# Two-layer block: delta rule, attention, HGRN, pooling, MLP and norms

A Trainium2 kernel in Tile, and a series of changes to it. Each change is traced through the code, then its result is given.

The kernel runs two residual layers over 1024 tokens of width 1024, held feature-major in two halves of 512 columns. Large projections split each fp32 operand into a high and a low F32R part, mostly with `split`, and `acc` sums three products per 128-row block, over up to eight blocks, into one PSUM tile. Python generators interleave the work: `proj` yields after each tile, `tick` advances the tasks in `beside`, and `weave` mixes recurrence or attention lanes with projection fills. Most weights pass through the `wr`, `wh` and `wl` slots, the residual `hh` occupies tags `x`, `y0` to `y2` and `z`, and scratch lives in `pd` and `pt`. Tile orders all of this by the accesses in code order and by the slots of each tag.

## The inputs

The reference program's inputs, by name, type and shape:

~~~text
x: float32 [1, 1024, 1024]
p: float32 [1, 1, 1024, 256]
norm_mix: float32 [1, 1024]
w_in: float32 [1, 1024, 2824]
conv_w: float32 [1, 4, 1536]
a_log: float32 [1, 4]
dt_bias: float32 [1, 4]
dn_norm: float32 [1, 128]
sinks: float32 [1, 8]
w_o: float32 [1, 1024, 1024]
norm_mlp: float32 [1, 1024]
w_up: float32 [1, 1024, 4096]
w_down: float32 [1, 4096, 1024]
norm_ple: float32 [1, 1024]
w_ple_gate: float32 [1, 1024, 1024]
w_ple_proj: float32 [1, 256, 1024]
norm_final: float32 [1024]
norm_mix_g_2: float32 [1, 1024]
w_in_2: float32 [1, 1024, 3328]
pool_w_2: float32 [1, 4, 64, 64]
pool_scale_2: float32 [1, 256]
hgrn_lb_logits_2: float32 [1, 768]
hgrn_norm_g_2: float32 [1, 768]
w_out_2: float32 [1, 1024, 1024]
norm_mlp_g_2: float32 [1, 1024]
w_up_2: float32 [1, 1024, 4096]
w_down_2: float32 [1, 4096, 1024]
final_norm_g_2: float32 [1024]
~~~

## The kernel

This version passes the check below. Parts that the changes do not touch are left out, as marked.

~~~python
import numpy as np
from contextlib import ExitStack
import concourse.bass as bass
import concourse.tile as tile
from concourse import mybir
from concourse._compat import with_exitstack
F32 = mybir.dt.float32
F32R = mybir.dt.float32r
I32 = mybir.dt.int32
ACTF = mybir.ActivationFunctionType
ALU = mybir.AluOpType
AX = mybir.AxisListType
S = 1024
D = 1024
KD = D // 128
H = 512
NC = S // 128
COLS = {}
_n = 0
for _name, _w in [
    ("norm_mix", 8), ("norm_mlp", 8), ("norm_ple", 8), ("norm_final", 8), ("norm_mix_2", 8),
    ("norm_mlp_2", 8), ("final_2", 8), ("conv", 48), ("dn_norm", 1), ("hgrn_g", 6), ("lb", 6),
    ("pool_scale", 2), ("a_log", 4), ("dt_bias", 4), ("sinks", 8), ("pool_inv", 2),
]:
    COLS[_name] = (_n, _n + _w)
    _n += _w
NSMALL = _n
CC = {}
_n = 0
for _name, _w in [
    ("ident", 128), ("perm", 128), ("triu", 128), ("slow", 128), ("masks", 5 * 64),
    ("amask", 256), ("sel", 8), ("pool_first", 32),
]:
    CC[_name] = (_n, _n + _w)
    _n += _w
NCONST, NFIRST = _n, 256
TAPS = None
BK = {}
@with_exitstack
def block_kernel(ctx: ExitStack, tc: tile.TileContext, A):
    nc = tc.nc
    V, SC, G, PE = nc.vector, nc.scalar, nc.gpsimd, nc.tensor
    const = ctx.enter_context(tc.tile_pool(name="const", bufs=1))
    pt = ctx.enter_context(tc.tile_pool(name="pt", bufs=2))
    pw = ctx.enter_context(tc.tile_pool(name="pw", bufs=3))
    pu = ctx.enter_context(tc.tile_pool(name="pu", bufs=32))
    ph = ctx.enter_context(tc.tile_pool(name="ph", bufs=1))
    pd = ctx.enter_context(tc.tile_pool(name="pd", bufs=1))
    psm = ctx.enter_context(tc.tile_pool(name="psm", bufs=2, space=bass.MemoryType.PSUM))
    psx = ctx.enter_context(tc.tile_pool(name="psx", bufs=2, space=bass.MemoryType.PSUM))
    dram = ctx.enter_context(tc.tile_pool(name="dram", bufs=1, space=bass.MemoryType.DRAM))
    def tl(pool, tag, bufs, w=H, dt=F32):
        return pool.tile([128, w], dt, tag=tag, name=tag, bufs=bufs)
    def tt(tag):
        return tl(pt, tag, TBUFS[tag])
    def ty(i):
        return tl(ph, f"y{i}", NY[i])
    def tz():
        return tl(ph, "z", NZ)
    def tx():
        return tl(ph, "x", NX, H + 3)
    def td(role, lane, dt=F32):
        return tl(pd, f"{role}{lane}", 2 if role == "tmp" else 1, dt=dt)
    turn = [0, 0, 0]
    def nxt(i, n):
        turn[i] = (turn[i] + 1) % n
        return turn[i]
    def tr(dt=F32):
        i = nxt(0, 24)
        return td(ROLES[i // 3], i % 3, dt)
    def th(h, k):
        i = HTAGS[h][k]
        return tx()[:, 0:H] if i == "x" else tz() if i == "z" else ty(int(i))
    def tu():
        return pu.tile([128, H], F32R, tag="u", name="u")
    def mmps():
        return psm.tile([128, H], F32, tag="m", name="m")
    def axps(lane=None):
        lane = nxt(1, 3) if lane is None else lane
        return psx.tile([128, H], F32, tag=f"x{lane}", name=f"x{lane}")
    def sm(w, tag):
        return tl(pt, tag, 3, w)
    def tap(name, t):
        if TAPS is not None and name in TAPS:
            nc.sync.dma_start(out=TAPS[name], in_=t)
    smalls = const.tile([128, NSMALL], F32, name="smalls")
    nc.scalar.dma_start(out=smalls, in_=A["smalls"])
    consts = [const.tile([128, n], F32, name=f"consts{i}") for i, n in enumerate((NFIRST, NCONST - NFIRST))]
    def small(name, i=0, n=1):
        a = COLS[name][0] + i
        return smalls[:, a:a + n]
    def cst(name):
        a, b = CC[name]
        return consts[0][:, a:b] if b <= NFIRST else consts[1][:, a - NFIRST:b - NFIRST]
    ident, triu, slow = cst("ident"), cst("triu"), cst("slow")
    ones = const.tile([128, 128], F32, name="ones")
    V.memset(ones, 1.0)
    def mask(l):
        a = cst("masks")[:, l * 64:(l + 1) * 64].rearrange("p (n b) -> p n b", b=1 << l)
        return a.unsqueeze(1).to_broadcast([128, 4, 64 >> l, 1 << l])
    def b4(ap, n=4):
        return ap.unsqueeze(1).to_broadcast([128, n, 128])
    def g4(t, n=4):
        return t.rearrange("p (a b) -> p a b", a=n)
    def col4(ap3):
        return ap3.to_broadcast([128, ap3.shape[1], 128])
    def odd(t, l, n=1):
        if n == 1:
            return t.rearrange("p (n x b) -> p n x b", x=2, b=1 << l)[:, :, 1]
        return t.rearrange("p (c n x b) -> p c n x b", c=n, x=2, b=1 << l)[:, :, :, 1]
    def half4(t, l):
        return t[:, 0:256].rearrange("p (c n b) -> p c n b", c=4, b=1 << l)
    def hs(h):
        return slice(h * H, (h + 1) * H)
    def cs(c):
        return slice(c * 128, (c + 1) * 128)
    def split(src, hi, lo, eng=V):
        SC.copy(hi, src)
        eng.tensor_tensor(lo, src, hi.bitcast(F32), ALU.subtract)
    early = []
    def load_w(src, queue=nc.sync, parts=1):
        if early and queue is nc.sync:
            return early.pop(0)
        n = src.shape[-1]
        raw, hi, lo = [tl(pw, t, b, 1024, dt)[:, :n] for t, b, dt in (("wr", 2, F32), ("wh", 3, F32R), ("wl", 3, F32R))]
        for i in range(parts):
            s = slice(i * n // parts, (i + 1) * n // parts)
            queue.dma_start(out=raw[:, s], in_=src[:, s])
            split(raw[:, s], hi[:, s], lo[:, s])
        return hi, lo
    def acc(ps, w, off, x):
        whi, wlo = w
        for k, (xh, xl) in enumerate(x):
            s = slice(off + k * 128, off + (k + 1) * 128)
            PE.matmul(ps, whi[:, s], xh, start=(k == 0), stop=False)
            PE.matmul(ps, whi[:, s], xl, start=False, stop=False)
            PE.matmul(ps, wlo[:, s], xh, start=False, stop=(k == len(x) - 1))
    def rsqrt(v, r, a):
        V.tensor_scalar(r.bitcast(I32), v.bitcast(I32), 1, None, ALU.arith_shift_right)
        V.tensor_scalar(r.bitcast(I32), r.bitcast(I32), -1.0, float(0x5F3759DF), ALU.mult, ALU.add)
        for _ in range(3):
            V.tensor_tensor(a, r, r, ALU.mult)
            V.scalar_tensor_tensor(a, v, -0.5, a, ALU.mult, ALU.mult)
            V.scalar_tensor_tensor(r, a, 1.5, r, ALU.add, ALU.mult)
        return r
    def rms(x, eps, r=None):
        a = tt("ac")
        SC.activation(a, x[0], ACTF.Square)
        for k in range(1, KD):
            sq = tt("sq")
            if r is not None and k % 2:
                G.tensor_tensor(sq, x[k], x[k], ALU.mult)
            else:
                SC.activation(sq, x[k], ACTF.Square)
            V.tensor_tensor(a, a, sq, ALU.add)
        yield
        ps = axps()
        for c in range(4):
            PE.matmul(ps[:, c:c + 1], a[:, cs(c)], ones[:, 0:1], start=True, stop=True)
        v, r, w = sm(4, "v4"), sm(4, "r4") if r is None else r, sm(4, "a4")
        V.tensor_scalar(v, ps[:, 0:4], 1.0 / D, eps, ALU.mult, ALU.add)
        rsqrt(v, r, w)
        return (yield from spread(r))
    def spread(r):
        d = tt("ac")
        V.tensor_tensor(g4(d), b4(ident), col4(r.unsqueeze(2)), ALU.mult)
        yield
        ps = axps()
        PE.matmul(ps, ones, d, start=True, stop=True)
        return ps
    def scaled(x, g, r):
        u = []
        for k in range(KD):
            f = tt("f")
            V.scalar_tensor_tensor(f, x[k], g[:, k:k + 1], r, ALU.mult, ALU.mult)
            hi, lo = tu(), tu()
            split(f, hi, lo, G if k % 2 else V)
            u.append((hi, lo))
        return u
    def normed(x, g, eps):
        return scaled(x, g, (yield from rms(x, eps)))
    def proj(u, srcs, evac, halves=(0, 1), head=0, tail=0, between=None, per=1):
        n = len(srcs)
        two = lambda a, b: [range(i, min(i + 2, b)) for i in range(a, b, 2)]
        steps = [(g, (h,)) for h in halves for g in two(0, head)]
        steps += [(g, halves) for g in two(head, n - tail)]
        steps += [(g, (h,)) for h in halves for g in two(n - tail, n)]
        for g, hv in steps:
            ws = [load_w(srcs[i]) for i in g]
            for h in hv:
                for i, w in zip(g, ws):
                    for m in range(per):
                        ps = mmps()
                        acc(ps, w, m * len(u[h]) * 128, u[h])
                        evac(i * per + m, h, ps)
                        tick()
                        yield
                if between is not None and h == 0 and g[-1] == n - 1:
                    between()
    def run(*tasks):
        for t in tasks:
            for _ in t:
                pass
    def value(task):
        while True:
            try:
                next(task)
            except StopIteration as e:
                return e.value
    beside = []
    def tick():
        for t in beside[:]:
            if next(t, "end") == "end":
                beside.remove(t)
    def aside(task):
        next(task)
        beside.append(task)
# ... lines 218 to 234 left out
    def mix_new(name):
        return {"d": dram.tile([D, S], F32, name=name), "u": {}, "done": set()}
    def mix_out(mix, i, h, f, direct):
        mix["done"].add((h, i))
        if direct:
            hi, lo = tu(), tu()
            split(f, hi, lo)
            mix["u"][h, i] = (hi, lo)
        else:
            nc.sync.dma_start(out=mix["d"][cs(i), hs(h)], in_=f)
    def mix_in(mix, h, rows):
        x = []
        for i in rows:
            if (h, i) not in mix["u"]:
                f = tt("f")
                nc.sync.dma_start(out=f, in_=mix["d"][cs(i), hs(h)])
                hi, lo = tu(), tu()
                split(f, hi, lo)
                mix["u"][h, i] = (hi, lo)
            x.append(mix["u"][h, i])
        return x
    def mixed(mix, h, rows):
        while not all((h, i) in mix["done"] for i in rows):
            yield
    def out_first(mix, rows, W, per, src, dst, *halves):
        n = [0]
        def ev(i, h, ps):
            n[0] += 1
            f = tt(("sq", "ac")[n[0] % 2])
            nc.sync.dma_start(out=f, in_=src[cs(i), hs(h)])
            V.tensor_tensor(f, ps, f, ALU.add)
            nc.sync.dma_start(out=dst[cs(i), hs(h)], in_=f)
# ... lines 267 to 270 left out
        yield from proj(x, W, ev, halves, per=per)
    def out_last(mix, rows, W, per, src, h):
        def ev(i, h, ps):
            x = th(h, i)
            nc.sync.dma_start(out=x, in_=src[cs(i), hs(h)])
            V.tensor_tensor(x, ps, x, ALU.add)
            hh[h][i] = x
        yield from mixed(mix, h, rows)
        yield from proj({h: mix_in(mix, h, rows)}, W, ev, (h,), per=per)
    def head_out(lane, new, o, eps, gcol, gate, mix, i, h, direct, row=None):
        sq = new()
        SC.activation(sq, o, ACTF.Square)
# ... lines 283 to 299 left out
    class Parts(list):
        def __init__(self, f):
            self.f, self.task = f, [None, None]
        def __call__(self):
            def go(h):
                self.append((yield from self.f(h)))
            h = self.task.index(None)
            self.task[h] = go(h)
            aside(self.task[h])
        def __getitem__(self, h):
            if len(self) <= h:
                run(*self.task[:h + 1])
            return list.__getitem__(self, h)
    def norm(gname, eps):
        return Parts(lambda h: normed(hh[h], small(gname, 0, KD), eps))
    xs, hm = dram.tile([D, S], F32, name="xs"), dram.tile([D, S], F32, name="hm")
    hh = [[None] * KD, [None] * KD]
    mix = mix_new("mix1")
    xx, xg, u, Rs = [[], []], [[], []], [None, None], [None, None]
    r8 = const.tile([128, NC], F32, name="r8")
    def start(h):
        for k in range(KD):
            t = th(h, k)
            nc.sync.dma_start(out=t, in_=A["xT"][cs(k), hs(h)])
            xx[h].append(t)
            if h == 0 and k == EK:
                early.append(load_w(A["w_in"][17]))
        for k in range(KD):
            hi, lo, g = tu(), tu(), small("norm_mix", k)
            SC.activation(hi, xx[h][k], ACTF.Copy, scale=g)
            V.scalar_tensor_tensor(lo, xx[h][k], g, hi.bitcast(F32), ALU.mult, ALU.subtract)
            xg[h].append((hi, lo))
        Rs[h] = td("b", 1 + h)
        SC.copy(Rs[h], value(rms(xx[h], 1e-6, r8[:, 4 * h:4 * h + 4])))
    w = load_w(A["w_in"][16], nc.scalar, EP)
    nc.scalar.dma_start(out=consts[0], in_=A["consts"][:, 0:NFIRST])
    start(0)
    early.insert(0, w)
    nc.scalar.dma_start(out=consts[1], in_=A["consts"][:, NFIRST:])
    ba = const.tile([128, 64], F32, name="ba")
    ba3 = ba.rearrange("p (c x) -> p c x", c=NC)
    wba = const.tile([128, 128], F32R, name="wba")
    w3 = wba.rearrange("p (k c) -> p k c", k=KD)
    rawba = td("tmp", 2)[:, 0:64]
    nc.scalar.dma_start(out=rawba, in_=A["w_ba"])
    r3 = rawba.rearrange("p (k c) -> p k c", k=KD)
    SC.copy(w3[:, :, 0:8], r3)
    V.tensor_tensor(w3[:, :, 8:16], r3, w3[:, :, 0:8].bitcast(F32), ALU.subtract)
    def gates_in(h):
        ps = mmps()
        for k in range(KD):
            for i in range(2):
                PE.matmul(ps[0:16, :], w3[:, k], xg[h][k][i], start=(k == 0 and i == 0), stop=(k == KD - 1 and i == 1))
        baF = td("tmp", h)
        SC.copy(baF[0:16, :], ps[0:16, :])
        baT = axps()
        for c in range(4):
            PE.matmul(baT[:, c * 8:c * 8 + 8], baF[0:16, cs(c)], cst("sel")[0:16, :], start=True, stop=True)
        V.tensor_tensor(
            ba3[:, 4 * h:4 * h + 4], baT[:, 0:32].rearrange("p (c x) -> p c x", c=4),
            r8[:, 4 * h:4 * h + 4].unsqueeze(2).to_broadcast([128, 4, 8]), ALU.mult,
        )
    def attn_in():
# ... lines 363 to 365 left out
        def rope_in(h):
            for t, n in ((cosT, "cos"), (sinT, "sin")):
                nc.scalar.dma_start(out=t[h], in_=A[n][:, hs(h)])
                G.tensor_tensor(t[h], t[h], Rs[h], ALU.mult)
        def ev(i, h, ps):
            x = td("tmp", nxt(2, 3))
            SC.activation(x, ps, ACTF.Copy, scale=0.125 if i < 4 else 1.0)
            pp = axps()
            d = dst[i][h]
            if i < 5:
                PE.matmul(pp, cst("perm"), x, start=True, stop=True)
                t = tt("r")
                V.tensor_tensor(t, pp, sinT[h], ALU.mult)
                G.tensor_tensor(x, x, cosT[h], ALU.mult)
                G.tensor_tensor(d, x, t, ALU.add)
            else:
                for c in range(4):
                    PE.transpose(pp[:, cs(c)], x[:, cs(c)], ident)
                V.tensor_tensor(g4(d), g4(pp), col4(r8[:, 4 * h:4 * h + 4].unsqueeze(2)), ALU.mult)
        rope_in(0)
        t = proj(xg, [A["w_in"][16 + i] for i in range(6)], ev, head=6)
        for i in range(XB):
            next(t)
# ... lines 389 to 392 left out
        gates_in(0)
        u[0] = scaled(xx[0], small("norm_mix", 0, KD), Rs[0])
        run(t)
        gates_in(1)
        u[1] = scaled(xx[1], small("norm_mix", 0, KD), Rs[1])
        return dst[:4], dst[4], dst[5]
    qkv = attn_in()
    def c3(name, w=32):
        t = const.tile([128, w], F32, name=name)
        return t, t.rearrange("p (c x) -> p c x", x=4)
    beta, beta3 = c3("beta")
    gg, gg3 = c3("gg")
    neg, neg3 = c3("neg")
    dec, dec3 = c3("dec", 96)
    tmp, tmp3 = c3("tmp")
    SC.activation(beta3, ba3[:, :, 0:4], ACTF.Sigmoid)
    xa, xa3, zz, z2 = dec[:, 0:32], dec3[:, 0:8], gg, neg
    V.tensor_tensor(xa3, ba3[:, :, 4:8], small("dt_bias", 0, 4).unsqueeze(1).to_broadcast([128, NC, 4]), ALU.add)
    ea = const.tile([128, 4], F32, name="ea")
    SC.activation(ea, small("a_log", 0, 4), ACTF.Exp)
    SC.activation(tmp, xa, ACTF.Abs)
    SC.activation(tmp, tmp, ACTF.Exp, scale=-1.0)
    V.tensor_scalar(zz, tmp, 2.0, None, ALU.add)
    V.reciprocal(zz, zz)
    V.tensor_tensor(zz, zz, tmp, ALU.mult)
    V.tensor_tensor(z2, zz, zz, ALU.mult)
    V.tensor_scalar(tmp, z2, 1.0 / 17, 1.0 / 15, ALU.mult, ALU.add)
    for i in (13, 11, 9, 7, 5, 3, 1):
        V.tensor_tensor(tmp, tmp, z2, ALU.mult)
        V.tensor_scalar(tmp, tmp, 1.0 / i, None, ALU.add)
    V.scalar_tensor_tensor(tmp, tmp, 2.0, zz, ALU.mult, ALU.mult)
    V.scalar_tensor_tensor(tmp, xa, 0.0, tmp, ALU.max, ALU.add)
    V.tensor_tensor(gg3, tmp3, ea.unsqueeze(1).to_broadcast([128, NC, 4]), ALU.mult)
    V.tensor_scalar(gg, gg, -1.0, None, ALU.mult)
    ps = axps()
    PE.matmul(ps[:, 0:32], triu, gg, start=True, stop=True)
    PE.matmul(ps[:, 32:64], slow, gg, start=True, stop=True)
    PE.matmul(ps[:, 64:96], ones, gg, start=True, stop=True)
    SC.activation(dec, ps[:, 0:96], ACTF.Exp)
    eG3, ekd3, dl3 = dec3[:, 0:8], dec3[:, 8:16], dec3[:, 16:24]
    V.tensor_scalar(neg, dec[:, 0:32], -1.0, None, ALU.mult)
    tap("gg", gg)
    tap("beta", beta)
    def attn(lane, qr, kr, vT, n, kv):
        blocks = [n] if n == 0 else [n - 1, n]
        nb = len(blocks)
        w = nb * 128
        r = slice(kv * 64, kv * 64 + 64)
        am = cst("amask")[:, 256 - w:256].unsqueeze(1).to_broadcast([128, 2, w])
        po = axps(lane)
        for jj in range(2):
            ps = axps(lane)
            p3 = ps[:, :2 * w].rearrange("p (j k) -> p j k", j=2)
            for i in range(2):
                q = qr[2 * jj + i][n // 4][r, cs(n % 4)]
                if n % 4 == 0:
                    for b, m in enumerate(blocks):
                        PE.matmul(p3[:, i, cs(b)], q, kr[m // 4][r, cs(m % 4)], start=True, stop=True)
                else:
                    PE.matmul(p3[:, i], q, kr[n // 4][r, (n % 4 - 1) * 128:(n % 4 + 1) * 128], start=True, stop=True)
            e = td("ab"[jj], lane)
            e3 = e[:, :2 * w].rearrange("p (j k) -> p j k", j=2)
            V.tensor_tensor(e3, p3, am, ALU.add)
# ... lines 456 to 488 left out
    tails = const.tile([128, 36], F32, name="tails")
# ... lines 490 to 493 left out
        def ev(i, h, ps):
            if i == 3:
                SC.activation(z, ps, ACTF.Sigmoid)
                V.tensor_tensor(z, ps, z, ALU.mult)
                return
            x = tx()
            tail = tails[:, (j * 3 + i) * 3:(j * 3 + i) * 3 + 3]
            SC.copy(x[:, 3:], ps)
            G.tensor_copy(x[:, 0:3], tail)
            if h == 0:
                G.tensor_copy(tail, x[:, H:])
            cw = lambda tp: small("conv", (i * 4 + j) * 4 + tp)
            t = ty(i)
            SC.activation(t, x[:, 3:], ACTF.Copy, scale=cw(3))
            for s in (1, 2, 3):
                V.scalar_tensor_tensor(t, x[:, 3 - s:3 - s + H], cw(3 - s), t, ALU.mult, ALU.add)
            r = tt("r")
            SC.activation(r, t, ACTF.Sigmoid)
            G.tensor_tensor(t, t, r, ALU.mult)
            y.append(t)
        return (y, z), proj(u, [A["w_in"][4 * j + i] for i in range(4)], ev, (h,))
    states = {}
    def delta(lane, j, h, y, z):
# ... lines 517 to 549 left out
        U = td("b", lane)
# ... lines 551 to 554 left out
        for c in range(4):
            PE.matmul(ps[:, cs(c)], kF[:, cs(c)], qF[:, cs(c)], start=True, stop=True)
        aT = td("e", lane)
        V.tensor_tensor(aT, ps, dT, ALU.mult)
        yield
        ps = axps(lane)
        for c in range(4):
            PE.transpose(ps[:, cs(c)], U[:, cs(c)], ident)
        L = td("c", lane)
        SC.copy(L, ps)
        X = td("d", lane)
        Y = td("a", lane)
        G.tensor_copy(g4(X), b4(ident))
        V.tensor_tensor(half4(Y, 0), odd(U, 0, 4), mask(0), ALU.mult)
        V.tensor_tensor(odd(X, 0, 4), odd(X, 0, 4), half4(Y, 0), ALU.subtract)
        yield
        for l in range(1, 5):
            py = axps(lane)
            for c in range(4):
                PE.matmul(py[:, c * 64:c * 64 + 64], L[:, cs(c)], odd(X[:, cs(c)], l), start=True, stop=True)
            Y, T = td("a", lane), td("b", lane)
            V.transpose(T, X)
            V.tensor_tensor(half4(Y, l), half4(py, l), mask(l), ALU.mult)
            yield
            pz = axps(lane)
            for c in range(4):
                PE.matmul(pz[:, c * 64:c * 64 + 64], T[:, cs(c)], Y[:, c * 64:c * 64 + 64], start=True, stop=True)
            V.tensor_tensor(odd(X, l, 4), odd(X, l, 4), half4(pz, l), ALU.subtract)
            yield
        for l in range(5, 7):
            b = 1 << l
            at = [(slice(i, i + b), slice(i + b, i + 2 * b)) for i in range(0, 128, 2 * b)]
            py = axps(lane)
            Y, T = td("a", lane), td("b", lane)
            if l == 5:
                V.transpose(T, X)
            else:
                px = axps(lane)
                for c in range(4):
                    PE.transpose(px[0:b, cs(c)][:, 0:b], X[0:b, cs(c)][:, 0:b], ident[0:b, 0:b])
                SC.copy(g4(T)[0:b, :, 0:b], g4(px)[0:b, :, 0:b])
            for c in range(4):
                for e, o in at:
# ... lines 598 to 662 left out
    def delta_ins(*jh):
        for j, h in jh:
            x, t = delta_in(j, h)
            yield from t
            i_[j, h] = x
    def after(fill, key, make):
        def task(lane):
            while key not in i_:
                next(fill, None)
            yield from make(lane, *i_.pop(key))
        return task
    run(delta_ins((0, 0)))
    weave([lambda lane, n=n, kv=kv: attn(lane, *qkv, n, kv) for n in range(NC) for kv in range(2)],
          delta_ins((1, 0), (2, 0)), RA)
    order = [(j, h) for h in range(2) for j in range(4)]
    un = norm("norm_mlp", 1e-6)
    wa, wb = [[A["w_o"][4 * p + i] for i in range(4)] for p in range(2)]
    def fills():
        yield from delta_ins(*order[3:])
        yield from out_first(mix, range(4), wa, 2, A["xT"], hm, 0, 1)
        yield from out_last(mix, range(4, 8), wb, 2, hm, 0)
        un()
    fill = fills()
    weave([after(fill, jh, lambda lane, *x, jh=jh: delta(lane, *jh, *x)) for jh in order], fill, R1)
    run(out_last(mix, range(4, 8), wb, 2, hm, 1))
    un()
    def taph(name):
        for h in range(2):
            for k in range(KD):
                tap(f"{name}{h}{k}", hh[h][k])
    def mlp(u, up, dn, between, before=None):
        for g in range(8):
            hid = [[], []]
            def ev(i, h, ps):
                hi, lo = tr(F32R), tr(F32R)
                hid[h].append((hi, lo))
                r = tt("r")
                SC.activation(r, ps, ACTF.Relu)
                V.tensor_tensor(r, r, r, ALU.mult)
                split(r, hi, lo)
            run(proj(u, [up[4 * g + i] for i in range(4)], ev, head=UP_HEAD if g == 0 else 0))
            both = [((p,), (0, 1)) for p in range(2)]
            if g == 7 and before is not None:
                before()
            if g == 7:
                both = [((0, 1), (h,)) for h in range(2)]
            for ps_, hv in both:
                for p in ps_:
                    ws = [load_w(dn[4 * g + 2 * p + i]) for i in range(2)]
                    for h in hv:
                        for i in range(2):
                            for m2 in range(2):
                                m = (2 * p + i) * 2 + m2
                                ps = mmps()
                                acc(ps, ws[i], m2 * 512, hid[h])
                                V.tensor_tensor(hh[h][m], hh[h][m], ps, ALU.add)
                                tick()
                if hv == (0,):
                    between()
    taph("h1_")
    pp_ = [[], []]
    wp = []
    def ple_in():
        def part(src):
            raw, hi, lo = ty(2), tr(F32R), tr(F32R)
            nc.sync.dma_start(out=raw, in_=src)
            split(raw, hi, lo)
            return hi, lo
        for h in range(2):
            pp_[h] += [part(A["pT"][cs(k), hs(h)]) for k in range(2)]
            wp.extend(part(A["w_proj"][2 * h + i]) for i in range(2))
    ug = norm("norm_ple", 1e-6)
    mlp(un, A["w_up"], A["w_down"], ug, ple_in)
    ug()
    taph("h2_")
    def ple_ev(i, h, ps):
        r = tt("r")
        SC.activation(r, ps, ACTF.Sigmoid)
        p2_ = axps()
        acc(p2_, wp[i // 2], (i % 2) * 256, pp_[h])
        V.tensor_tensor(r, r, p2_, ALU.mult)
        G.tensor_tensor(hh[h][i], hh[h][i], r, ALU.add)
    gfm = const.tile([128, KD], F32, name="gfm")
    V.tensor_tensor(gfm, small("norm_final", 0, KD), small("norm_mix_2", 0, KD), ALU.mult)
    g2 = const.tile([128, KD], F32, name="g2")
    V.tensor_tensor(g2, small("norm_final", 0, KD), small("norm_final", 0, KD), ALU.mult)
    v, rr, vw = [const.tile([128, 16], F32, name=f"ms{i}") for i in range(3)]
    def norms(h):
        sums = [tt("ac"), tt("ac")]
        for k in range(KD):
            sq = tt("sq")
            SC.activation(sq, hh[h][k], ACTF.Square)
            for i, a in enumerate(sums):
                g = g2[:, k:k + 1] if i else 1.0
                if k:
                    V.scalar_tensor_tensor(a, sq, g, a, ALU.mult, ALU.add)
                else:
                    V.tensor_scalar(a, sq, g, None, ALU.mult)
        yield
        ps = axps()
        for i, a in enumerate(sums):
            for c in range(4):
                PE.matmul(ps[:, 4 * i + c:4 * i + c + 1], a[:, cs(c)], ones[:, 0:1], start=True, stop=True)
        v1, v2 = v[:, 8 + 4 * h:12 + 4 * h], v[:, 4 * h:4 * h + 4]
        V.tensor_scalar(v1, ps[:, 0:4], 1.0 / D, 1e-6, ALU.mult, ALU.add)
        V.tensor_scalar(v2, ps[:, 4:8], 1.0 / D, None, ALU.mult)
        V.scalar_tensor_tensor(v2, v1, 1e-5, v2, ALU.mult, ALU.add)
        now = slice(4, 16) if h else slice(0, 4)
        rsqrt(v[:, now], rr[:, now], vw[:, now])
        return scaled(hh[h], gfm, (yield from spread(rr[:, 4 * h:4 * h + 4])))
    def keep():
        for h in range(2):
            r = yield from spread(rr[:, 8 + 4 * h:12 + 4 * h])
            for k in range(KD):
                V.scalar_tensor_tensor(hh[h][k], hh[h][k], small("norm_final", k), r, ALU.mult, ALU.mult)
                nc.scalar.dma_start(out=xs[cs(k), hs(h)], in_=hh[h][k])
                if k % KEEP == KEEP - 1:
                    yield
# ... lines 781 to 783 left out
    lbs = const.tile([128, 6], F32, name="lbs")
    lbm = const.tile([128, 6], F32, name="lbm")
# ... lines 786 to 794 left out
    def pool_in():
        x = [[tr(), tr()], [tr(), tr()]]
        def ev(i, h, ps):
            SC.copy(x[i][h], ps)
        return x, ev
    def pool_mix(lane, x):
        def add(s, h, w, r=slice(0, 128)):
            o = ty(nxt(2, 3))
            (G if h else V).tensor_tensor(o[r, w:], s[h][r, w:], s[h][r, :H - w], ALU.add)
            if h:
                G.tensor_tensor(o[r, 0:w], s[1][r, 0:w], s[0][r, H - w:], ALU.add)
            else:
                G.tensor_copy(o[r, 0:w], s[0][r, 0:w])
            return o
# ... lines 809 to 830 left out
    def hgrn_in(j):
        t = [[tr() for _ in range(4)] + [tz()] for _ in range(2)]
        def ev(i, h, ps):
            q, f, k, vT, g = t[h]
            if i == 1:
                SC.activation(k, ps, ACTF.Sigmoid, scale=-1.0)
                SC.activation(f, ps, ACTF.Sigmoid)
                G.tensor_scalar(k, k, lbm[:, j:j + 1], None, ALU.mult)
                G.tensor_scalar(f, f, lbm[:, j:j + 1], lbs[:, j:j + 1], ALU.mult, ALU.add)
            elif i == 2:
                e = ty(0)
                SC.copy(e, ps)
                pp = axps()
                for c in range(4):
                    PE.transpose(pp[:, cs(c)], e[:, cs(c)], ident)
                SC.copy(vT, pp)
            else:
                d = g if i else q
                SC.activation(d, ps, ACTF.Sigmoid)
                V.tensor_tensor(d, ps, d, ALU.mult)
        return t, ev
    states2 = {}
    def hgrn(lane, j, h, q, f, k, vT, g, direct):
        sc = tx()[:, 0:H]
        ps = axps(lane)
        for c in range(4):
            PE.matmul(ps[:, cs(c)], k[:, cs(c)], q[:, cs(c)], start=True, stop=True)
        V.tensor_tensor(g4(sc), g4(ps), b4(ident), ALU.mult)
        yield
        V.tensor_tensor(q, q, f, ALU.mult)
        for l in range(7):
            b = 1 << l
            ps = axps(lane)
            if l == 0:
                p = tt("r")[:, 0:256]
                pairs = [t.rearrange("p (n x) -> p n x", x=2) for t in (q, k)]
                V.tensor_tensor(p, pairs[0][:, :, 1], pairs[1][:, :, 0], ALU.mult)
                PE.matmul(ps[:, 0:256], ones, p, start=True, stop=True)
                V.copy_predicated(odd(sc, l, 4), mask(l).bitcast(I32), half4(ps, l))
            elif l < TOP2:
                for c in range(4):
                    PE.matmul(ps[:, c * 64:c * 64 + 64], k[:, cs(c)], odd(q[:, cs(c)], l), start=True, stop=True)
                V.copy_predicated(odd(sc, l, 4), mask(l).bitcast(I32), half4(ps, l))
            else:
                at = [(slice(i, i + b), slice(i + b, i + 2 * b)) for i in range(0, 128, 2 * b)]
                for e, o in at:
                    for c in range(4):
                        PE.matmul(ps[e, c * b:c * b + b], g4(k)[:, c, e], g4(q)[:, c, o], start=True, stop=True)
                    SC.copy(g4(sc)[e, :, o], ps[e, :4 * b].rearrange("p (c n) -> p c n", c=4))
            yield
            nb = H // (2 * b)
            q4, k4, f4 = [t.rearrange("p (n x b) -> p n x b", x=2, b=b) for t in (q, k, f)]
            t0, t1 = f4[:, :, 0, b - 1:b], f4[:, :, 1, b - 1:b]
            V.tensor_tensor(q4[:, :, 1], q4[:, :, 1], t0.to_broadcast([128, nb, b]), ALU.mult)
            G.tensor_tensor(k4[:, :, 0], k4[:, :, 0], t1.to_broadcast([128, nb, b]), ALU.mult)
            G.tensor_tensor(t1, t0, t1, ALU.mult)
        ps = axps(lane)
        for c in range(4):
            PE.transpose(ps[:, cs(c)], k[:, cs(c)], ident)
        kT = ty(lane)
        SC.copy(kT, ps)
# ... lines 892 to 937 left out
    def fills2():
        for j in range(1, 6):
            yield from ins(False, j)
            done.add(j)
        yield from out_first(mix, range(6), wa, 1, xs, hm, 0, 1)
    done = {0}
    def task2(lane, j, h):
        while j not in done:
            next(fill, None)
        yield from hgrn(lane, j, h, *i_.pop((j, h)), j >= 4)
    fill = fills2()
    tasks = [lambda lane, j=j, h=h: task2(lane, j, h) for j in range(6) for h in range(2)]
    tasks.insert(POOL_AT, lambda lane: pool_mix(lane, *i_.pop("pool")))
    weave(tasks, fill, R5)
    run(out_last(mix, range(6, 8), wb, 4, hm, 0))
    un()
    run(out_last(mix, range(6, 8), wb, 4, hm, 1))
    un()
    taph("h5_")
    def final(h):
        r = yield from rms(hh[h], 1e-5)
        for k in range(KD):
            t = hh[h][k]
            V.scalar_tensor_tensor(t, t, small("final_2", k), r, ALU.mult, ALU.mult)
            (nc.sync, nc.scalar)[k % 2 if h else 0].dma_start(out=A["out"][cs(k), hs(h)], in_=t)
    mlp(un, A["w_up_2"], A["w_down_2"], lambda: aside(final(0)))
    run(final(1))
    taph("h6_")
NX, NY, NZ = 3, (4, 3, 3), 5
HTAGS = "xxx0z121", "000zzz21"
XB = 5
TOP2 = 5
ROLES = ("a", "b", "c", "d", "e", "g", "tmp", "tmp")
R5, R1 = 0.9, 0.35
POOL_AT = 2
KEEP = 2
EP, EK = 2, 7
RA = 0.1
WO_TAIL, UP_HEAD, GATE_HEAD, GATE_TAIL, IN2_HEAD = 4, 4, 4, 4, 6
TBUFS = {"sq": 2, "ac": 2, "r": 2, "f": 2}
def _consts():
    c = np.zeros((128, NCONST), np.float32)
    i = np.arange(128)
    def put(name, v):
        c[: v.shape[0], CC[name][0]:CC[name][0] + v.shape[1]] = v
    put("ident", np.eye(128))
    put("triu", i[:, None] <= i[None, :])
    put("slow", i[:, None] > i[None, :])
    put("perm", (i[:, None] ^ 32) == i[None, :])
    ms = []
    for l in range(5):
        n = np.arange(64) >> l
        ms.append((i[:, None] >> l) == 2 * n[None, :])
    put("masks", np.concatenate(ms, 1))
    prev = np.where(i[None, :] > i[:, None], 0.0, -1e30)
    cur = np.where(i[None, :] <= i[:, None], 0.0, -1e30)
    put("amask", np.concatenate([prev, cur], 1))
    put("sel", (np.arange(16)[:, None] % 8) == np.arange(8)[None, :])
    first = np.zeros((128, 32))
    for t in range(2):
        for half in range(2):
            win = (2, 4, 8, 16)[2 * t + half]
            first[half * 64:half * 64 + 64, t * 16:(t + 1) * 16] = 1.0 / np.minimum(np.arange(16) + 1, win)
    put("pool_first", first)
    return c
def _rope():
    inv = (1.0 / (np.float32(10000.0) ** (np.arange(32, dtype=np.float32) * np.float32(2.0 / 64)))).astype(np.float32)
    ang = (np.arange(S, dtype=np.float32)[:, None] * inv[None, :]).astype(np.float32).astype(np.float64)
    cos, sin = np.cos(ang).T.astype(np.float32), np.sin(ang).T.astype(np.float32)
    return np.concatenate([cos] * 4, 0), np.concatenate([-sin, sin] * 2, 0)
def _pack(w):
    k, n = w.shape
    return w.reshape(k // 128, 128, n // 128, 128).transpose(2, 1, 0, 3).reshape(n // 128, 128, k)
def _pack_part(w, per):
    k, n = w.shape
    w = w.reshape(k // 128, 128, n // 128 // per, per, 128).transpose(2, 1, 3, 0, 4)
    return w.reshape(n // 128 // per, 128, per * k)
def _pack_down(w):
    return w.reshape(8, 4, 128, 4, 2, 128).transpose(0, 3, 2, 4, 1, 5).reshape(32, 128, 1024)
def _cols(v):
    return v.reshape(-1, 128).T
def _arrays(x, p, norm_mix, w_in, conv_w, a_log, dt_bias, dn_norm, sinks, w_o, norm_mlp, w_up, w_down,
            norm_ple, w_ple_gate, w_ple_proj, norm_final, norm_mix_g_2, w_in_2, pool_w_2, pool_scale_2,
            hgrn_lb_logits_2, hgrn_norm_g_2, w_out_2, norm_mlp_g_2, w_up_2, w_down_2, final_norm_g_2):
# ... lines 1022 to 1068 left out
def kernel(**inputs):
    import concourse.bacc as bacc
    from concourse.bass_utils import run_bass_kernel_spmd
    arrays = _arrays(**{n: np.asarray(v) for n, v in inputs.items()})
    nc = bacc.Bacc("TRN2", target_bir_lowering=False, num_devices=1)
    aps = {n: nc.dram_tensor(f"in_{n}", a.shape, F32, kind="ExternalInput").ap() for n, a in arrays.items()}
    aps["out"] = nc.dram_tensor("out_0", (D, S), F32, kind="ExternalOutput").ap()
    with tile.TileContext(nc) as tc:
        block_kernel(tc, aps)
    r = run_bass_kernel_spmd(nc, [{f"in_{n}": a for n, a in arrays.items()}], core_ids=[0])
    return np.ascontiguousarray(r.results[0]["out_0"].T).reshape(1, S, D)
~~~

## The check

Each version is built for the chip and then run in the instruction-level simulator with its race detector on. The run must end, and the outputs must be finite and agree with the reference within bounds. A version can fail by a data race (a PSUM bank conflict among them), a semaphore race, a deadlock, NaN or inf, wrong values, a read of memory that it has not written, or a refusal by the build. The simulator fills memory that was never written with NaN and refuses most reads of bytes that still belong to an earlier tile. Tile gives a tile its slot at its first write; tiles of one tag take their slots in the order in which the code first writes them, while other ready work may be reordered; a deadlock over slots is found when the kernel is built.

## Change 1, to the kernel above

~~~diff
--- before.py
+++ after.py
@@ -118,15 +118,13 @@
         SC.copy(hi, src)
         eng.tensor_tensor(lo, src, hi.bitcast(F32), ALU.subtract)
     early = []
-    def load_w(src, queue=nc.sync, parts=1):
+    def load_w(src, queue=nc.sync):
         if early and queue is nc.sync:
             return early.pop(0)
-        n = src.shape[-1]
-        raw, hi, lo = [tl(pw, t, b, 1024, dt)[:, :n] for t, b, dt in (("wr", 2, F32), ("wh", 3, F32R), ("wl", 3, F32R))]
-        for i in range(parts):
-            s = slice(i * n // parts, (i + 1) * n // parts)
-            queue.dma_start(out=raw[:, s], in_=src[:, s])
-            split(raw[:, s], hi[:, s], lo[:, s])
+        raw = tl(pw, "wr", 2, 1024)[:, :src.shape[-1]]
+        queue.dma_start(out=raw, in_=src)
+        hi, lo = [tl(pw, t, 3, 1024, F32R)[:, :src.shape[-1]] for t in ("wh", "wl")]
+        split(raw, hi, lo)
         return hi, lo
     def acc(ps, w, off, x):
         whi, wlo = w
@@ -322,8 +320,6 @@
             t = th(h, k)
             nc.sync.dma_start(out=t, in_=A["xT"][cs(k), hs(h)])
             xx[h].append(t)
-            if h == 0 and k == EK:
-                early.append(load_w(A["w_in"][17]))
         for k in range(KD):
             hi, lo, g = tu(), tu(), small("norm_mix", k)
             SC.activation(hi, xx[h][k], ACTF.Copy, scale=g)
@@ -331,10 +327,9 @@
             xg[h].append((hi, lo))
         Rs[h] = td("b", 1 + h)
         SC.copy(Rs[h], value(rms(xx[h], 1e-6, r8[:, 4 * h:4 * h + 4])))
-    w = load_w(A["w_in"][16], nc.scalar, EP)
+    early += [load_w(A["w_in"][16 + i], nc.scalar) for i in range(2)]
     nc.scalar.dma_start(out=consts[0], in_=A["consts"][:, 0:NFIRST])
     start(0)
-    early.insert(0, w)
     nc.scalar.dma_start(out=consts[1], in_=A["consts"][:, NFIRST:])
     ba = const.tile([128, 64], F32, name="ba")
     ba3 = ba.rearrange("p (c x) -> p c x", c=NC)
@@ -971,7 +966,6 @@
 R5, R1 = 0.9, 0.35
 POOL_AT = 2
 KEEP = 2
-EP, EK = 2, 7
 RA = 0.1
 WO_TAIL, UP_HEAD, GATE_HEAD, GATE_TAIL, IN2_HEAD = 4, 4, 4, 4, 6
 TBUFS = {"sq": 2, "ac": 2, "r": 2, "f": 2}
~~~

The change makes `load_w` bring in and split each weight block whole, and it fetches `w_in` blocks 16 and 17 on the scalar queue before `start(0)` instead of one there and one inside `start`. Two things are to be checked: whether `early` hands `proj` blocks 16 and 17 in that order, and whether the `wr`, `wh` and `wl` slots held from that point are released without a circular wait.

Both calls in the new list pass `nc.scalar`, so `if early and queue is nc.sync:` is false each time, and `early +=` leaves blocks 16 and 17 in that order. `start` no longer calls `load_w`. In `attn_in`, `head=6` makes the first step of `proj` the pair `i` = 0, 1 on half 0, and its two default-queue calls reach `return early.pop(0)`. Source 16 gets block 16 and source 17 gets block 17; the list is then empty and later calls load afresh.

The two blocks take 2 of 2 `wr` slots and 2 of 3 `wh` and `wl` slots. A `wr` slot is released by the copy and the subtraction in `split`, which for these two blocks need only the load. Block 18 takes the third `wh` and `wl`, and block 19 waits for block 16's 8 × 3 = 24 matmuls. Those read `xg[0]`, made in `start(0)` from tags outside `pw`, and write tag `m`, which `SC.activation` in `ev` reads into `td("tmp", nxt(2, 3))`. No link of that chain takes a `pw` slot, so no circle closes.

Verdict: it passes the check.

Result: the version passed the check.

## Change 2, to the kernel above

~~~diff
--- before.py
+++ after.py
@@ -144,10 +144,12 @@
             V.scalar_tensor_tensor(r, a, 1.5, r, ALU.add, ALU.mult)
         return r
     def rms(x, eps, r=None):
-        a = tt("ac")
+        w = x[0].shape[-1]
+        n = w // 128
+        a = tt("ac")[:, 0:w]
         SC.activation(a, x[0], ACTF.Square)
         for k in range(1, KD):
-            sq = tt("sq")
+            sq = tt("sq")[:, 0:w]
             if r is not None and k % 2:
                 G.tensor_tensor(sq, x[k], x[k], ALU.mult)
             else:
@@ -155,17 +157,18 @@
             V.tensor_tensor(a, a, sq, ALU.add)
         yield
         ps = axps()
-        for c in range(4):
+        for c in range(n):
             PE.matmul(ps[:, c:c + 1], a[:, cs(c)], ones[:, 0:1], start=True, stop=True)
-        v, r, w = sm(4, "v4"), sm(4, "r4") if r is None else r, sm(4, "a4")
-        V.tensor_scalar(v, ps[:, 0:4], 1.0 / D, eps, ALU.mult, ALU.add)
-        rsqrt(v, r, w)
+        v, r, t = sm(4, "v4")[:, 0:n], sm(4, "r4")[:, 0:n] if r is None else r, sm(4, "a4")[:, 0:n]
+        V.tensor_scalar(v, ps[:, 0:n], 1.0 / D, eps, ALU.mult, ALU.add)
+        rsqrt(v, r, t)
         return (yield from spread(r))
     def spread(r):
-        d = tt("ac")
-        V.tensor_tensor(g4(d), b4(ident), col4(r.unsqueeze(2)), ALU.mult)
-        yield
-        ps = axps()
+        n = r.shape[-1]
+        d = tt("ac")[:, 0:n * 128]
+        V.tensor_tensor(g4(d, n), b4(ident, n), col4(r.unsqueeze(2)), ALU.mult)
+        yield
+        ps = axps()[:, 0:n * 128]
         PE.matmul(ps, ones, d, start=True, stop=True)
         return ps
     def scaled(x, g, r):
@@ -332,9 +335,9 @@
         Rs[h] = td("b", 1 + h)
         SC.copy(Rs[h], value(rms(xx[h], 1e-6, r8[:, 4 * h:4 * h + 4])))
     w = load_w(A["w_in"][16], nc.scalar, EP)
-    nc.scalar.dma_start(out=consts[0], in_=A["consts"][:, 0:NFIRST])
     start(0)
     early.insert(0, w)
+    nc.scalar.dma_start(out=consts[0], in_=A["consts"][:, 0:NFIRST])
     nc.scalar.dma_start(out=consts[1], in_=A["consts"][:, NFIRST:])
     ba = const.tile([128, 64], F32, name="ba")
     ba3 = ba.rearrange("p (c x) -> p c x", c=NC)
@@ -690,7 +693,7 @@
         for h in range(2):
             for k in range(KD):
                 tap(f"{name}{h}{k}", hh[h][k])
-    def mlp(u, up, dn, between, before=None):
+    def mlp(u, up, dn, parts, done, before=None):
         for g in range(8):
             hid = [[], []]
             def ev(i, h, ps):
@@ -701,24 +704,26 @@
                 V.tensor_tensor(r, r, r, ALU.mult)
                 split(r, hi, lo)
             run(proj(u, [up[4 * g + i] for i in range(4)], ev, head=UP_HEAD if g == 0 else 0))
-            both = [((p,), (0, 1)) for p in range(2)]
-            if g == 7 and before is not None:
-                before()
-            if g == 7:
-                both = [((0, 1), (h,)) for h in range(2)]
-            for ps_, hv in both:
+            if g < 7:
+                steps = [((p,), (0, 1), slice(0, H)) for p in range(2)]
+            else:
+                steps = [((0, 1), (h,), s) for h, s in parts]
+                if before is not None:
+                    before()
+            for n, (ps_, hv, s) in enumerate(steps):
                 for p in ps_:
                     ws = [load_w(dn[4 * g + 2 * p + i]) for i in range(2)]
                     for h in hv:
+                        x = [(hi[:, s], lo[:, s]) for hi, lo in hid[h]]
                         for i in range(2):
                             for m2 in range(2):
-                                m = (2 * p + i) * 2 + m2
-                                ps = mmps()
-                                acc(ps, ws[i], m2 * 512, hid[h])
-                                V.tensor_tensor(hh[h][m], hh[h][m], ps, ALU.add)
+                                t = hh[h][(2 * p + i) * 2 + m2][:, s]
+                                ps = mmps()[:, s]
+                                acc(ps, ws[i], m2 * 512, x)
+                                V.tensor_tensor(t, t, ps, ALU.add)
                                 tick()
-                if hv == (0,):
-                    between()
+                if g == 7:
+                    done(n)
     taph("h1_")
     pp_ = [[], []]
     wp = []
@@ -732,8 +737,7 @@
             pp_[h] += [part(A["pT"][cs(k), hs(h)]) for k in range(2)]
             wp.extend(part(A["w_proj"][2 * h + i]) for i in range(2))
     ug = norm("norm_ple", 1e-6)
-    mlp(un, A["w_up"], A["w_down"], ug, ple_in)
-    ug()
+    mlp(un, A["w_up"], A["w_down"], [(h, slice(0, H)) for h in range(2)], lambda n: ug(), ple_in)
     taph("h2_")
     def ple_ev(i, h, ps):
         r = tt("r")
@@ -954,14 +958,17 @@
     run(out_last(mix, range(6, 8), wb, 4, hm, 1))
     un()
     taph("h5_")
-    def final(h):
-        r = yield from rms(hh[h], 1e-5)
-        for k in range(KD):
-            t = hh[h][k]
+    parts = [(0, slice(0, H)), (1, slice(0, 256)), (1, slice(256, H))]
+    def final(n):
+        h, s = parts[n]
+        x = [t[:, s] for t in hh[h]]
+        r = yield from rms(x, 1e-5)
+        for k, t in enumerate(x):
             V.scalar_tensor_tensor(t, t, small("final_2", k), r, ALU.mult, ALU.mult)
-            (nc.sync, nc.scalar)[k % 2 if h else 0].dma_start(out=A["out"][cs(k), hs(h)], in_=t)
-    mlp(un, A["w_up_2"], A["w_down_2"], lambda: aside(final(0)))
-    run(final(1))
+            queue = nc.scalar if n == 2 and k % 2 else nc.sync
+            queue.dma_start(out=A["out"][cs(k), h * H + s.start:h * H + s.stop], in_=t)
+    mlp(un, A["w_up_2"], A["w_down_2"], parts, lambda n: aside(final(n)))
+    run(*beside)
     taph("h6_")
 NX, NY, NZ = 3, (4, 3, 3), 5
 HTAGS = "xxx0z121", "000zzz21"
@@ -971,7 +978,7 @@
 R5, R1 = 0.9, 0.35
 POOL_AT = 2
 KEEP = 2
-EP, EK = 2, 7
+EP, EK = 2, 6
 RA = 0.1
 WO_TAIL, UP_HEAD, GATE_HEAD, GATE_TAIL, IN2_HEAD = 4, 4, 4, 4, 6
 TBUFS = {"sq": 2, "ac": 2, "r": 2, "f": 2}
~~~

The change lets `rms`, `spread` and the last step of `mlp` work on column slices, finishes the output in three parts, and moves the `consts[0]` load after `start(0)`. Two things are to be checked: whether every `final` task runs to its end and scales its slice of `hh` only after that slice's last accumulation, and whether `ident` is written before each `spread` that reads it.

In the last `g`, `done(n)` stands after both values of `p`, so all 8 tiles of the slice have been accumulated when `final(n)` issues its squares. A `final` yields once in `rms` and once in `spread`; `aside` runs it to the first yield, and two of the next step's 2 × 4 = 8 ticks end it. The third is driven by `run(*beside)`. This place holds.

`CC` puts `ident` in columns 0 to 127, below `NFIRST` = 256, so `cst` takes it from `consts[0]`. The load `nc.scalar.dma_start(out=consts[0], in_=A["consts"][:, 0:NFIRST])` now stands below `start(0)`. Inside `start(0)`, `value(rms(` drives the generator through `spread` to its return. There `V.tensor_tensor(g4(d, n), b4(ident, n), col4(r.unsqueeze(2)), ALU.mult)` is issued while `consts[0]` has no earlier write.

Tile follows code order, so the load becomes a write after that read and cannot precede it. The multiply reads 128 columns that nothing has filled. A chip would take whatever SBUF held there, so the fault is real on it too.

Verdict: it reads memory that it has not written, or goes out of bounds.

Result: the version read memory that it had not written, or went out of bounds.

~~~text
RuntimeError: Attempt to read data for sbuf tensor consts0_83 (id: 7) accessed memory that's uninitialized
~~~

## Change 3, to the kernel above

~~~diff
--- before.py
+++ after.py
@@ -144,10 +144,12 @@
             V.scalar_tensor_tensor(r, a, 1.5, r, ALU.add, ALU.mult)
         return r
     def rms(x, eps, r=None):
-        a = tt("ac")
+        w = x[0].shape[-1]
+        n = w // 128
+        a = tt("ac")[:, 0:w]
         SC.activation(a, x[0], ACTF.Square)
         for k in range(1, KD):
-            sq = tt("sq")
+            sq = tt("sq")[:, 0:w]
             if r is not None and k % 2:
                 G.tensor_tensor(sq, x[k], x[k], ALU.mult)
             else:
@@ -155,17 +157,18 @@
             V.tensor_tensor(a, a, sq, ALU.add)
         yield
         ps = axps()
-        for c in range(4):
+        for c in range(n):
             PE.matmul(ps[:, c:c + 1], a[:, cs(c)], ones[:, 0:1], start=True, stop=True)
-        v, r, w = sm(4, "v4"), sm(4, "r4") if r is None else r, sm(4, "a4")
-        V.tensor_scalar(v, ps[:, 0:4], 1.0 / D, eps, ALU.mult, ALU.add)
-        rsqrt(v, r, w)
+        v, r, t = sm(4, "v4")[:, 0:n], sm(4, "r4")[:, 0:n] if r is None else r, sm(4, "a4")[:, 0:n]
+        V.tensor_scalar(v, ps[:, 0:n], 1.0 / D, eps, ALU.mult, ALU.add)
+        rsqrt(v, r, t)
         return (yield from spread(r))
     def spread(r):
-        d = tt("ac")
-        V.tensor_tensor(g4(d), b4(ident), col4(r.unsqueeze(2)), ALU.mult)
-        yield
-        ps = axps()
+        n = r.shape[-1]
+        d = tt("ac")[:, 0:n * 128]
+        V.tensor_tensor(g4(d, n), b4(ident, n), col4(r.unsqueeze(2)), ALU.mult)
+        yield
+        ps = axps()[:, 0:n * 128]
         PE.matmul(ps, ones, d, start=True, stop=True)
         return ps
     def scaled(x, g, r):
@@ -690,7 +693,7 @@
         for h in range(2):
             for k in range(KD):
                 tap(f"{name}{h}{k}", hh[h][k])
-    def mlp(u, up, dn, between, before=None):
+    def mlp(u, up, dn, parts, done, before=None):
         for g in range(8):
             hid = [[], []]
             def ev(i, h, ps):
@@ -701,24 +704,26 @@
                 V.tensor_tensor(r, r, r, ALU.mult)
                 split(r, hi, lo)
             run(proj(u, [up[4 * g + i] for i in range(4)], ev, head=UP_HEAD if g == 0 else 0))
-            both = [((p,), (0, 1)) for p in range(2)]
-            if g == 7 and before is not None:
-                before()
-            if g == 7:
-                both = [((0, 1), (h,)) for h in range(2)]
-            for ps_, hv in both:
+            if g < 7:
+                steps = [((p,), (0, 1), slice(0, H)) for p in range(2)]
+            else:
+                steps = [((0, 1), (h,), s) for h, s in parts]
+                if before is not None:
+                    before()
+            for n, (ps_, hv, s) in enumerate(steps):
                 for p in ps_:
                     ws = [load_w(dn[4 * g + 2 * p + i]) for i in range(2)]
                     for h in hv:
+                        x = [(hi[:, s], lo[:, s]) for hi, lo in hid[h]]
                         for i in range(2):
                             for m2 in range(2):
-                                m = (2 * p + i) * 2 + m2
-                                ps = mmps()
-                                acc(ps, ws[i], m2 * 512, hid[h])
-                                V.tensor_tensor(hh[h][m], hh[h][m], ps, ALU.add)
+                                t = hh[h][(2 * p + i) * 2 + m2][:, s]
+                                ps = mmps()[:, s]
+                                acc(ps, ws[i], m2 * 512, x)
+                                V.tensor_tensor(t, t, ps, ALU.add)
                                 tick()
-                if hv == (0,):
-                    between()
+                if g == 7:
+                    done(n)
     taph("h1_")
     pp_ = [[], []]
     wp = []
@@ -732,8 +737,7 @@
             pp_[h] += [part(A["pT"][cs(k), hs(h)]) for k in range(2)]
             wp.extend(part(A["w_proj"][2 * h + i]) for i in range(2))
     ug = norm("norm_ple", 1e-6)
-    mlp(un, A["w_up"], A["w_down"], ug, ple_in)
-    ug()
+    mlp(un, A["w_up"], A["w_down"], [(h, slice(0, H)) for h in range(2)], lambda n: ug(), ple_in)
     taph("h2_")
     def ple_ev(i, h, ps):
         r = tt("r")
@@ -954,14 +958,19 @@
     run(out_last(mix, range(6, 8), wb, 4, hm, 1))
     un()
     taph("h5_")
-    def final(h):
-        r = yield from rms(hh[h], 1e-5)
-        for k in range(KD):
-            t = hh[h][k]
+    parts = [(0, slice(0, H)), (1, slice(0, 256)), (1, slice(256, H))]
+    def final(n):
+        h, s = parts[n]
+        x = [t[:, s] for t in hh[h]]
+        r = yield from rms(x, 1e-5)
+        for k, t in enumerate(x):
             V.scalar_tensor_tensor(t, t, small("final_2", k), r, ALU.mult, ALU.mult)
-            (nc.sync, nc.scalar)[k % 2 if h else 0].dma_start(out=A["out"][cs(k), hs(h)], in_=t)
-    mlp(un, A["w_up_2"], A["w_down_2"], lambda: aside(final(0)))
-    run(final(1))
+            queue = nc.scalar if n == 2 and k % 2 else nc.sync
+            queue.dma_start(out=A["out"][cs(k), h * H + s.start:h * H + s.stop], in_=t)
+            if k in FY:
+                yield
+    mlp(un, A["w_up_2"], A["w_down_2"], parts, lambda n: aside(final(n)))
+    run(*beside)
     taph("h6_")
 NX, NY, NZ = 3, (4, 3, 3), 5
 HTAGS = "xxx0z121", "000zzz21"
@@ -971,7 +980,8 @@
 R5, R1 = 0.9, 0.35
 POOL_AT = 2
 KEEP = 2
-EP, EK = 2, 7
+FY = (1, 3, 5)
+EP, EK = 2, 6
 RA = 0.1
 WO_TAIL, UP_HEAD, GATE_HEAD, GATE_TAIL, IN2_HEAD = 4, 4, 4, 4, 6
 TBUFS = {"sq": 2, "ac": 2, "r": 2, "f": 2}
~~~

The change lets `rms`, `spread` and the last step of `mlp` work on column slices, finishes the output in three parts with yields at `FY`, and sets `EK` to 6. Two things are to be checked: whether the PSUM tile behind `r` keeps its slot across the yields until `final` last reads it, and whether `tick` and `run(*beside)` bring every `final` task to its end.

`spread` returns `r` from `ps = axps()[:, 0:n * 128]`, and `final` reads it in eight `V.scalar_tensor_tensor` calls, with yields after `k` = 1, 3 and 5. Tile releases a tile only after all its accessors, so the slot stays with `r` through `k` = 7. While `final` is suspended, `mlp` takes PSUM only through `mmps`, tag `m` of `psm`. `axps` rotates over three tags of two slots each, and three `final` tasks take two tiles each: six tiles, two per tag. None of them needs a slot that another of them holds.

`aside` runs a task to the yield in `rms`. One tick brings it to the yield in `spread`, three more to the yields in `FY`, and a fifth issues `k` = 6 and 7 and ends it. Each last step has 2 × 4 = 8 ticks, so `final(0)` ends during the second step and `final(1)` during the third. `final(2)` enters `beside` after the last tick, and `run(*beside)` exhausts it, so all eight row blocks of every part are stored.

Verdict: it passes the check.

Result: the version passed the check.

## Change 4, on top of change 1

~~~diff
--- before.py
+++ after.py
@@ -28,12 +28,12 @@
 CC = {}
 _n = 0
 for _name, _w in [
-    ("ident", 128), ("perm", 128), ("triu", 128), ("slow", 128), ("masks", 5 * 64),
+    ("ident", 128), ("ones", 128), ("perm", 128), ("triu", 128), ("slow", 128), ("masks", 7 * 128),
     ("amask", 256), ("sel", 8), ("pool_first", 32),
 ]:
     CC[_name] = (_n, _n + _w)
     _n += _w
-NCONST, NFIRST = _n, 256
+NCONST, NFIRST = _n, 384
 TAPS = None
 BK = {}
 @with_exitstack
@@ -92,12 +92,9 @@
     def cst(name):
         a, b = CC[name]
         return consts[0][:, a:b] if b <= NFIRST else consts[1][:, a - NFIRST:b - NFIRST]
-    ident, triu, slow = cst("ident"), cst("triu"), cst("slow")
-    ones = const.tile([128, 128], F32, name="ones")
-    V.memset(ones, 1.0)
+    ident, ones, triu, slow = cst("ident"), cst("ones"), cst("triu"), cst("slow")
     def mask(l):
-        a = cst("masks")[:, l * 64:(l + 1) * 64].rearrange("p (n b) -> p n b", b=1 << l)
-        return a.unsqueeze(1).to_broadcast([128, 4, 64 >> l, 1 << l])
+        return cst("masks")[:, l * 128:(l + 1) * 128]
     def b4(ap, n=4):
         return ap.unsqueeze(1).to_broadcast([128, n, 128])
     def g4(t, n=4):
@@ -108,6 +105,9 @@
         if n == 1:
             return t.rearrange("p (n x b) -> p n x b", x=2, b=1 << l)[:, :, 1]
         return t.rearrange("p (c n x b) -> p c n x b", c=n, x=2, b=1 << l)[:, :, :, 1]
+    def odd4(ap, l):
+        a = odd(ap, l)
+        return a.unsqueeze(1).to_broadcast([128, 4] + list(a.shape[1:]))
     def half4(t, l):
         return t[:, 0:256].rearrange("p (c n b) -> p c n b", c=4, b=1 << l)
     def hs(h):
@@ -158,8 +158,6 @@
         v, r, w = sm(4, "v4"), sm(4, "r4") if r is None else r, sm(4, "a4")
         V.tensor_scalar(v, ps[:, 0:4], 1.0 / D, eps, ALU.mult, ALU.add)
         rsqrt(v, r, w)
-        return (yield from spread(r))
-    def spread(r):
         d = tt("ac")
         V.tensor_tensor(g4(d), b4(ident), col4(r.unsqueeze(2)), ALU.mult)
         yield
@@ -396,20 +394,19 @@
         t = const.tile([128, w], F32, name=name)
         return t, t.rearrange("p (c x) -> p c x", x=4)
     beta, beta3 = c3("beta")
-    gg, gg3 = c3("gg")
-    neg, neg3 = c3("neg")
-    dec, dec3 = c3("dec", 96)
     tmp, tmp3 = c3("tmp")
     SC.activation(beta3, ba3[:, :, 0:4], ACTF.Sigmoid)
-    xa, xa3, zz, z2 = dec[:, 0:32], dec3[:, 0:8], gg, neg
+    xa, xa3 = c3("xa")
     V.tensor_tensor(xa3, ba3[:, :, 4:8], small("dt_bias", 0, 4).unsqueeze(1).to_broadcast([128, NC, 4]), ALU.add)
     ea = const.tile([128, 4], F32, name="ea")
     SC.activation(ea, small("a_log", 0, 4), ACTF.Exp)
     SC.activation(tmp, xa, ACTF.Abs)
     SC.activation(tmp, tmp, ACTF.Exp, scale=-1.0)
+    zz, _ = c3("zz")
     V.tensor_scalar(zz, tmp, 2.0, None, ALU.add)
     V.reciprocal(zz, zz)
     V.tensor_tensor(zz, zz, tmp, ALU.mult)
+    z2, _ = c3("z2")
     V.tensor_tensor(z2, zz, zz, ALU.mult)
     V.tensor_scalar(tmp, z2, 1.0 / 17, 1.0 / 15, ALU.mult, ALU.add)
     for i in (13, 11, 9, 7, 5, 3, 1):
@@ -417,14 +414,17 @@
         V.tensor_scalar(tmp, tmp, 1.0 / i, None, ALU.add)
     V.scalar_tensor_tensor(tmp, tmp, 2.0, zz, ALU.mult, ALU.mult)
     V.scalar_tensor_tensor(tmp, xa, 0.0, tmp, ALU.max, ALU.add)
+    gg, gg3 = c3("gg")
     V.tensor_tensor(gg3, tmp3, ea.unsqueeze(1).to_broadcast([128, NC, 4]), ALU.mult)
     V.tensor_scalar(gg, gg, -1.0, None, ALU.mult)
     ps = axps()
     PE.matmul(ps[:, 0:32], triu, gg, start=True, stop=True)
     PE.matmul(ps[:, 32:64], slow, gg, start=True, stop=True)
     PE.matmul(ps[:, 64:96], ones, gg, start=True, stop=True)
+    dec, dec3 = c3("dec", 96)
     SC.activation(dec, ps[:, 0:96], ACTF.Exp)
     eG3, ekd3, dl3 = dec3[:, 0:8], dec3[:, 8:16], dec3[:, 16:24]
+    neg, neg3 = c3("neg")
     V.tensor_scalar(neg, dec[:, 0:32], -1.0, None, ALU.mult)
     tap("gg", gg)
     tap("beta", beta)
@@ -558,10 +558,8 @@
         L = td("c", lane)
         SC.copy(L, ps)
         X = td("d", lane)
-        Y = td("a", lane)
-        G.tensor_copy(g4(X), b4(ident))
-        V.tensor_tensor(half4(Y, 0), odd(U, 0, 4), mask(0), ALU.mult)
-        V.tensor_tensor(odd(X, 0, 4), odd(X, 0, 4), half4(Y, 0), ALU.subtract)
+        V.tensor_tensor(g4(X), g4(U), b4(mask(0)), ALU.mult)
+        V.tensor_tensor(g4(X), b4(ident), g4(X), ALU.subtract)
         yield
         for l in range(1, 5):
             py = axps(lane)
@@ -569,7 +567,7 @@
                 PE.matmul(py[:, c * 64:c * 64 + 64], L[:, cs(c)], odd(X[:, cs(c)], l), start=True, stop=True)
             Y, T = td("a", lane), td("b", lane)
             V.transpose(T, X)
-            V.tensor_tensor(half4(Y, l), half4(py, l), mask(l), ALU.mult)
+            V.tensor_tensor(half4(Y, l), half4(py, l), odd4(mask(l), l), ALU.mult)
             yield
             pz = axps(lane)
             for c in range(4):
@@ -742,6 +740,13 @@
     g2 = const.tile([128, KD], F32, name="g2")
     V.tensor_tensor(g2, small("norm_final", 0, KD), small("norm_final", 0, KD), ALU.mult)
     v, rr, vw = [const.tile([128, 16], F32, name=f"ms{i}") for i in range(3)]
+    def spread(r):
+        d = tt("ac")
+        V.tensor_tensor(g4(d), b4(ident), col4(r.unsqueeze(2)), ALU.mult)
+        yield
+        p = axps()
+        PE.matmul(p, ones, d, start=True, stop=True)
+        return p
     def norms(h):
         sums = [tt("ac"), tt("ac")]
         for k in range(KD):
@@ -856,16 +861,10 @@
         for l in range(7):
             b = 1 << l
             ps = axps(lane)
-            if l == 0:
-                p = tt("r")[:, 0:256]
-                pairs = [t.rearrange("p (n x) -> p n x", x=2) for t in (q, k)]
-                V.tensor_tensor(p, pairs[0][:, :, 1], pairs[1][:, :, 0], ALU.mult)
-                PE.matmul(ps[:, 0:256], ones, p, start=True, stop=True)
-                V.copy_predicated(odd(sc, l, 4), mask(l).bitcast(I32), half4(ps, l))
-            elif l < TOP2:
+            if l < TOP2:
                 for c in range(4):
                     PE.matmul(ps[:, c * 64:c * 64 + 64], k[:, cs(c)], odd(q[:, cs(c)], l), start=True, stop=True)
-                V.copy_predicated(odd(sc, l, 4), mask(l).bitcast(I32), half4(ps, l))
+                V.copy_predicated(odd(sc, l, 4), odd4(mask(l).bitcast(I32), l), half4(ps, l))
             else:
                 at = [(slice(i, i + b), slice(i + b, i + 2 * b)) for i in range(0, 128, 2 * b)]
                 for e, o in at:
@@ -958,7 +957,7 @@
     mlp(un, A["w_up_2"], A["w_down_2"], lambda: aside(final(0)))
     run(final(1))
     taph("h6_")
-NX, NY, NZ = 3, (4, 3, 3), 5
+NX, NY, NZ = 3, (4, 3, 3), 4
 HTAGS = "xxx0z121", "000zzz21"
 XB = 5
 TOP2 = 5
@@ -966,6 +965,8 @@
 R5, R1 = 0.9, 0.35
 POOL_AT = 2
 KEEP = 2
+FY = (1, 3, 5)
+EP, EK = 2, 6
 RA = 0.1
 WO_TAIL, UP_HEAD, GATE_HEAD, GATE_TAIL, IN2_HEAD = 4, 4, 4, 4, 6
 TBUFS = {"sq": 2, "ac": 2, "r": 2, "f": 2}
~~~

The change reads `ones` and seven full-width masks from the constant array, rewrites the level-0 steps of `delta` and `hgrn`, gives the gate intermediates separate tiles, and sets `NZ` to 4. Two things are to be checked: whether `_consts` fills the `ones` and `masks` columns with what `cst`, `mask` and `odd4` now read, and whether four `z` slots suffice without a circular wait.

`_consts` starts from `np.zeros((128, NCONST), np.float32)`, and its `put` calls name `ident`, `triu`, `slow`, `perm`, `masks`, `amask`, `sel` and `pool_first`. The 128 columns that `CC` now reserves for `ones` stay 0, and `V.memset(ones, 1.0)` is gone. In `rms` the sum over `ones[:, 0:1]` gives 0, and `PE.matmul(ps, ones, d, start=True, stop=True)` returns 0 in all 512 columns. `final` multiplies every finite `hh` element by that `r`, so it stores zeros.

`masks` is a second fault. The loop still builds five 64-column blocks, 320 of 896 columns, so `mask(0)` reads two old levels side by side and `mask(3)` to `mask(6)` are zero. The first `rms`, inside `start(0)`, precedes every use of a mask, and the last one erases what they did.

`HTAGS` has one `z` for half 0 and three for half 1, so `hh` needs four `z` slots and `NZ` gives four. Here slots decide when a tile is written, not its contents; a circle would stop the build, so this count cannot alter the zeros.

Verdict: it gives wrong values.

Result: the version gave wrong values.

~~~text
output 0 (1, 1024, 1024): relative error 1.000e+00 (under 2e-2 is asked for); farthest at (0, 679, 5): 0.0 for 5.401823997497559
~~~
